# A change to a kernel

A Trainium2 kernel in Tile. Each change is traced through the code before it is run; then its result is given, and at the end why.

## The inputs

From the reference program:

~~~python
D_MODEL = 1024
BATCH = 1
SEQ = 256
DEPTH = 2
GRID_W = 64
CTX_LEN = 256
N_MIXERS = 2
EPS = 1e-6
NA_HEADS = 16
NA_HEAD_DIM = D_MODEL // NA_HEADS
WIN_H = 8
WIN_W = 16
HG_HEADS = 8
HG_EXPAND = 128
HG_FDIM = HG_HEADS * HG_EXPAND
HG_HEAD_V = D_MODEL // HG_HEADS
CHUNK = 64
D_FF = -(-(8 * D_MODEL) // (3 * 256)) * 256
N_NA_LAYERS = (DEPTH + 1) // 2
N_HG_LAYERS = DEPTH // 2
kernel_name = 'hybrid_na_hgrn2_dit_block'
_drawn_inputs = setup_inputs
def setup_inputs(seed: int = 0) -> dict:
    key = jax.random.key(seed)
    ks = jax.random.split(key, 20)
    f32 = jnp.float32
    def w(k, shape, fan_in):
        return jax.random.normal(k, shape, f32) * fan_in ** -0.5
    def gain(k, shape):
        return 1.0 + 0.02 * jax.random.normal(k, shape, f32)
    return {
        'x': jax.random.normal(ks[0], (BATCH, SEQ, D_MODEL), f32),
        'c': jax.random.normal(ks[1], (BATCH, D_MODEL), f32),
        'ctx': jax.random.normal(ks[2], (BATCH, CTX_LEN, D_MODEL), f32),
        'c_ctx': jax.random.normal(ks[3], (D_MODEL,), f32),
        'ada_w': w(ks[4], (DEPTH, D_MODEL, 6 * D_MODEL), D_MODEL),
        'ada_b': 0.02 * jax.random.normal(ks[5], (DEPTH, 6 * D_MODEL), f32),
        'norm1_g': gain(ks[6], (DEPTH, D_MODEL)),
        'norm2_g': gain(ks[7], (DEPTH, D_MODEL)),
        'na_w_qkv': w(ks[8], (N_NA_LAYERS, D_MODEL, 3 * D_MODEL), D_MODEL),
        'na_w_o': w(ks[9], (N_NA_LAYERS, D_MODEL, D_MODEL), D_MODEL),
        'na_q_gain': gain(ks[10], (N_NA_LAYERS, NA_HEAD_DIM)),
        'na_k_gain': gain(ks[11], (N_NA_LAYERS, NA_HEAD_DIM)),
        'na_rpb': 0.2 * jax.random.normal(ks[12], (N_NA_LAYERS, NA_HEADS, 2 * WIN_H - 1, 2 * WIN_W - 1), f32),
        'hg_w_in': w(ks[13], (N_HG_LAYERS, D_MODEL, 3 * HG_FDIM + 2 * D_MODEL), D_MODEL),
        'hg_lower': 0.5 * jax.random.normal(ks[14], (DEPTH, 2, HG_FDIM), f32),
        'hg_norm_g': gain(ks[15], (N_HG_LAYERS, HG_HEAD_V)),
        'hg_w_o': w(ks[16], (N_HG_LAYERS, D_MODEL, D_MODEL), D_MODEL),
        'ffn_w_in': w(ks[17], (DEPTH, D_MODEL, 2 * D_FF), D_MODEL),
        'ffn_w_out': w(ks[18], (DEPTH, D_FF, D_MODEL), D_FF),
    }
def setup_inputs(seed=0):
    import zlib
    import numpy as np
    out = dict(_drawn_inputs(seed))
    spreads = {}
    factors = {'norm1_g': 6.269,
     'norm2_g': 2.964,
     'na_q_gain': 8.0,
     'na_k_gain': 8.0,
     'na_rpb': 7.759,
     'hg_lower': 5.12,
     'hg_norm_g': 7.36}
    for name, (base, spread) in spreads.items():
        noise = np.random.default_rng([zlib.crc32(name.encode()), seed]).standard_normal(out[name].shape)
        drawn = base * np.exp(spread * noise) if base else spread * noise
        out[name] = jnp.asarray(drawn.astype(out[name].dtype))
    for name, factor in factors.items():
        out[name] = (out[name] * factor).astype(out[name].dtype)
    return out
~~~

## The kernel

This version passes the check below. Parts that the changes do not touch are left out, as marked.

~~~python
from contextlib import ExitStack
import concourse.bass as bass
import concourse.tile as tile
from concourse import mybir
from concourse.masks import make_identity
from concourse._compat import with_exitstack
F32 = mybir.dt.float32
F32R = mybir.dt.float32r
I32 = mybir.dt.int32
U8 = mybir.dt.uint8
AF = mybir.ActivationFunctionType
ALU = mybir.AluOpType
AX = mybir.AxisListType
P = 128
T = 512
D = 1024
KT = D // P
DFF = 2816
NFF = DFF // P
NH = 16
DH = 64
HG = 8
EPS = 1e-6
NEG = -1e30
MAGIC = float(0x5F3759DF)
LAT = slice(0, 256)
CTX = slice(256, 512)
HALVES = ((0, LAT), (1, CTX))
FFN_ADA = ((0, 5), (1, 1), (1, 0), (1, 2), (1, 4), (1, 3))
def cap(ap, off, dims):
    return bass.AP(ap.tensor, ap.offset + off, [list(ap.ap[0])] + [list(d) for d in dims])
class Block:
    def __init__(self, ctx, tc, ins, out):
        self.ctx, self.tc, self.nc, self.out = ctx, tc, tc.nc, out
        for k, v in ins.items():
            setattr(self, "in_" + k, v)
        self.const = self.pool(ctx, "const", 1)
        self.wpool = self.pool(ctx, "wpool", 2)
        self.apool = self.pool(ctx, "apool", 2)
        self.spool = self.pool(ctx, "spool", 2)
        self.psum = ctx.enter_context(tc.tile_pool(name="psum", bufs=2, space=bass.MemoryType.PSUM))
    def pool(self, ctx, name, bufs):
        return ctx.enter_context(self.tc.tile_pool(name=name, bufs=bufs, reuse_waits="tile"))
    def bank(self, tag="mm"):
        return self.psum.tile([P, T], F32, tag=tag, name=tag, bufs=3 if tag == "mm" else 2)
    def mm(self):
        return self.bank("mm")
    def mixed(self):
        self.turn = (getattr(self, "turn", -1) + 1) % 7
        return self.bank(("mm", "ax0", "ax1", "mm", "ax0", "ax1", "mm")[self.turn])
    def setup(self):
        nc, const = self.nc, self.const
        self.eps = const.tile([P, 1], F32, name="eps")
        nc.vector.memset(self.eps, EPS)
        warm = self.spool.tile([P, 1], F32, name="warm", tag="warm")
        nc.scalar.activation(warm, self.eps, AF.Sigmoid)
        self.ident = const.tile([P, P], F32, name="ident")
        make_identity(nc, self.ident)
        self.ones = const.tile([P, P], F32, name="ones")
        nc.gpsimd.memset(self.ones, 1.0)
        self.cs = const.tile([P, KT, 32], F32, name="cs")
        nc.gpsimd.memset(self.cs, 0.0)
        self.pick = const.tile([P, 2, 32], F32, name="pick")
# ... lines 64 to 66 left out
        with ExitStack() as ctx:
            ip = self.pool(ctx, "init", 1)
            crow = ip.tile([16, P], F32, name="crow")
            nc.scalar.dma_start(crow[0:8], self.in_c.rearrange("b (j p) -> (b j) p", p=P))
            nc.scalar.dma_start(crow[8:16], self.in_c_ctx.rearrange("(j p) -> j p", p=P))
            xt = ip.tile([P, 4, D], F32, name="xt")
# ... lines 73 to 75 left out
            rows = ip.tile([P, 2, P], F32, name="rows")
# ... lines 77 to 85 left out
            ss = ip.tile([P, 4], F32, name="ss")
            junk = ip.tile([P, D], mybir.dt.bfloat16, name="junk")
# ... lines 88 to 96 left out
            self.cols = const.tile([P, 2, P], F32, name="cols")
# ... lines 98 to 106 left out
            self.q_gain = const.tile([P, 1], F32, name="q_gain")
            nc.vector.tensor_scalar_mul(self.q_gain, c1[:, 33:34], -(DH**-0.5))
            self.k_gain = c1[:, 34:35]
            self.omlb = const.tile([P, 16], F32, name="omlb")
            self.nomlb = const.tile([P, 16], F32, name="nomlb")
# ... lines 112 to 114 left out
            self.mod = [const.tile([P, 6, KT, 2], F32, name=f"mod{l}") for l in range(2)]
            self.gs = [const.tile([P, 2, KT, 2], F32, name=f"gs{l}") for l in range(2)]
            self.x = [const.tile([P, T], F32, name=f"x{k}") for k in range(KT)]
            self.hh = [const.tile([P, T], F32R, name=f"hh{k}") for k in range(KT)]
            self.hl = [const.tile([P, T], F32R, name=f"hl{k}") for k in range(KT)]
            for k in range(KT):
                if k == 4:
                    yb = self.mixed()
                    for tt in range(4):
                        t = slice(tt * P, (tt + 1) * P)
                        dg = ip.tile([P, P], F32, name="dg")
                        nc.vector.tensor_scalar_mul(dg, self.ident, y[:, tt : tt + 1])
                        nc.tensor.matmul(yb[:, t], self.ones, dg, start=True, stop=True, skip_group_check=True)
                    y0 = ip.tile([P, T], F32, name="y0")
# ... lines 129 to 135 left out
            for i in range(3):
                pool, bufs = (self.wpool, 2) if i < 2 else (ip, 1)
                ws.append(
                    [pool.tile([P, KT, 256], dt, name=n, tag=n, bufs=bufs)
# ... lines 140 to 143 left out
            for qd in range(4):
# ... lines 145 to 154 left out
                if qd < 3:
                    self.ada_first(ip, qd + 1)
                for (raw, wh, wl), banks in zip(ws, self.early):
                    for tt in range(4):
                        i = tt % 2
                        self.toks(
                            banks[tt // 2][:, i * 256 : (i + 1) * 256], (wh, wl), tt, (2 * qd, 2 * qd + 1),
                            qd == 0 and i == 0, qd == 3 and i == 1,
                        )
    def masks(self):
        nc, const = self.nc, self.const
        self.lv = const.tile([P, 6, 32], U8, name="lv")
        with ExitStack() as ctx:
            mp = self.pool(ctx, "mp", 2)
            a = mp.tile([P, 32], I32, name="mka")
            b = mp.tile([P, 32], I32, name="mkb")
            nc.gpsimd.iota(a, pattern=[[1, 32]], base=0, channel_multiplier=0)
            nc.gpsimd.iota(b, pattern=[[0, 32]], base=0, channel_multiplier=1)
            nc.vector.tensor_scalar(b, b, 31, None, op0=ALU.bitwise_and)
            nc.vector.tensor_tensor(a, a, b, op=ALU.bitwise_xor)
            for lg in range(5):
                c = mp.tile([P, 32], I32, name="mkc")
                nc.vector.tensor_scalar(c, a, lg, None, op0=ALU.logical_shift_right)
                nc.vector.tensor_scalar(self.lv[:, lg], c, 1, None, op0=ALU.is_equal)
            nc.vector.tensor_scalar(self.lv[:, 5], a, 0, None, op0=ALU.is_equal)
    def ada_rows(self, tiles, cs=None):
        nc = self.nc
        cs = self.cs if cs is None else cs
        last = len(tiles) - 1 if isinstance(tiles, list) else KT - 1
        ps = self.psum.tile([P, T], F32, tag="ada", name="ada_ps", bufs=1)
        for k, w in enumerate(tiles):
            for j in range(4):
                nc.tensor.matmul(
# ... lines 188 to 195 left out
        row = self.spool.tile([P, 256], F32, name="ada_row", tag="ada_row", bufs=1)
        nc.vector.tensor_copy(row, ps[:, 0:256])
        for b in range(2):
            nc.tensor.transpose(ps[:, 256 + b * P : 256 + (b + 1) * P], row[:, b * P : (b + 1) * P], self.ident)
        return ps[:, 256:512]
    def ada_put(self, l, m, k0, nj, cols, j0):
        nc = self.nc
        mod = self.mod[l][:, m, k0 : k0 + 2 * nj]
        bias = self.ada_b[l][:, m * KT + k0 : m * KT + k0 + 2 * nj]
        nc.vector.tensor_tensor(
            mod.rearrange("p (j b) s -> p j b s", b=2),
            cap(cols, 32 * j0, [[32, nj], [P, 2], [1, 2]]),
            cap(bias, 0, [[2, nj], [1, 2], [0, 2]]),
            op=ALU.add,
        )
        if m in (1, 4):
            g = self.n1g[l] if m == 1 else self.n2g[l]
            nc.vector.scalar_tensor_tensor(
                self.gs[l][:, m // 4, k0 : k0 + 2 * nj],
                mod,
                1.0,
                cap(g, k0, [[1, 2 * nj], [0, 2]]),
                op0=ALU.add,
                op1=ALU.mult,
            )
    def ada_first(self, ip, qd):
        nc = self.nc
        ps = self.psum.tile([P, T], F32, tag="ada", name="ada_ps", bufs=1)
        for k in range(KT):
            w = ip.tile([P, 2, 256], F32, name="ada_first", bufs=18)
# ... lines 226 to 241 left out
        row = self.spool.tile([P, 256], F32, name="ada_row", tag="ada_row", bufs=1)[:, 0:P]
        nc.vector.tensor_copy(row, ps[:, 0:P])
        nc.tensor.transpose(ps[:, 256 : 256 + P], row, self.ident)
        for m in (1, 0):
            mod = self.mod[0][:, m, 2 * qd : 2 * qd + 2]
            nc.vector.tensor_tensor(
                mod,
                cap(ps[:, :], 256 + 64 * m, [[32, 2], [1, 2]]),
                cap(self.ada_b[0], m * KT + 2 * qd, [[1, 2], [0, 2]]),
                op=ALU.add,
            )
        nc.vector.scalar_tensor_tensor(
            self.gs[0][:, 0, 2 * qd : 2 * qd + 2], self.mod[0][:, 1, 2 * qd : 2 * qd + 2], 1.0,
            cap(self.n1g[0], 2 * qd, [[1, 2], [0, 2]]), op0=ALU.add, op1=ALU.mult,
        )
    def ada(self, l, params, pool=None):
        nc = self.nc
        for m in params:
            def tiles():
                for k in range(KT):
                    w = (pool or self.apool).tile([P, D], F32, name="ada_raw", tag="ada_raw")
                    nc.sync.dma_start(w, self.in_ada_w[l, k * P : (k + 1) * P, m * D : (m + 1) * D])
                    yield w
            self.ada_put(l, m, 0, 4, self.ada_rows(tiles()), 0)
    def ada_steps(self, l, params):
        nc = self.nc
        def pair(m, k):
            ws = []
            for e in range(2):
                w = self.apool.tile([P, D], F32, name="ada_raw", tag="ada_raw")
                nc.sync.dma_start(w, self.in_ada_w[l, (k + e) * P : (k + e + 1) * P, m * D : (m + 1) * D])
                ws.append(w)
            return ws
        todo = [(m, k) for m in params for k in range(0, KT, 2)]
        ws, turn = pair(*todo[0]), None
        yield
        for n, (m, k) in enumerate(todo):
            if k == 0:
                ps = self.psum.tile([P, T], F32, tag="ada", name="ada_ps", bufs=1)
            for e, w in enumerate(ws):
                for j in range(4):
                    nc.tensor.matmul(
                        ps[32 * j : 32 * j + 32, 0:256], self.cs[:, k + e, :], w[:, j * 256 : (j + 1) * 256],
                        start=(k + e == 0), stop=(k + e == KT - 1), tile_position=(0, 32 * j), skip_group_check=True,
                    )
            if n < len(todo) - 1:
                ws = pair(*todo[n + 1])
            if k == KT - 2:
                row = self.spool.tile([P, 256], F32, name="ada_row", tag="ada_row", bufs=1)
                nc.vector.tensor_copy(row, ps[:, 0:256])
                yield
                for b in range(2):
                    nc.tensor.transpose(ps[:, 256 + b * P : 256 + (b + 1) * P], row[:, b * P : (b + 1) * P], self.ident)
                self.ada_put(l, m, 0, 4, ps[:, 256:512], 0)
            else:
                yield
    def ada_aside(self, params, pool, eng=None):
        nc = self.nc
        eng = eng or nc.vector
        for l, m in params:
            ns = 1 if l == 1 and m > 1 else 2
            acc = [pool.tile([P, D], F32, name=f"ada_acc{s}", tag=f"ada_acc{s}", bufs=1) for s in range(ns)]
            for k in range(KT):
                w = self.apool.tile([P, D], F32, name="ada_raw", tag="ada_raw")
                nc.sync.dma_start(w, self.in_ada_w[l, k * P : (k + 1) * P, m * D : (m + 1) * D])
                for s in range(ns):
                    c = self.cs[:, k, s : s + 1]
                    if k == 0:
                        eng.tensor_scalar_mul(acc[s], w, c)
                    else:
                        eng.scalar_tensor_tensor(acc[s], w, c, acc[s], op0=ALU.mult, op1=ALU.add)
                if k < KT - 1:
                    yield
            self.ada_put(l, m, 0, 4, self.ada_rows(acc, self.pick), 0)
            yield
    def norm_begin(self):
        self.acc = self.spool.tile([P, T], F32, name="acc", tag="acc", bufs=1)
    def norm_add(self, k, r):
        nc = self.nc
        if k == 0:
            nc.scalar.square(self.acc[:, r], self.x[k][:, r])
            if r.start == 0:
                warm = self.spool.tile([P, 1], F32, name="warm", tag="warm")
                nc.scalar.activation(warm, self.acc[:, 0:1], AF.Abs_reciprocal_sqrt, bias=self.eps, scale=1.0)
            return
        sq = self.spool.tile([P, 256], F32, name="sq", tag="sq")
        nc.scalar.square(sq, self.x[k][:, r])
        if k < KT - 1:
            nc.vector.tensor_tensor(self.acc[:, r], self.acc[:, r], sq, op=ALU.add)
        else:
            self.sq_last = sq
    def norm_end(self, l, which, s, r):
        nc = self.nc
        ps = self.mixed()[:, 0:256]
        nc.tensor.matmul(ps, self.ones, self.acc[:, r], start=True, stop=False)
        nc.tensor.matmul(ps, self.ones, self.sq_last, start=False, stop=True)
        y = self.spool.tile([P, 256], F32, name="rs_y", tag="rs_y")
        z = self.spool.tile([P, 256], F32, name="rs_z", tag="rs_z", bufs=1)
        nc.scalar.activation(y, ps, AF.Abs_reciprocal_sqrt, bias=self.eps, scale=1.0 / D)
# ... lines 341 to 343 left out
        for k in range(KT):
            self.modulate(l, which, k, s, r, y)
    def modulate(self, l, which, k, s, r, y):
        nc = self.nc
        t = self.spool.tile([P, 256], F32, name="ht", tag="ht")
        sh = self.mod[l][:, 3 * which, k, s : s + 1]
        nc.vector.scalar_tensor_tensor(
            t, self.x[k][:, r], self.gs[l][:, which, k, s : s + 1], y, op0=ALU.mult, op1=ALU.mult
        )
        nc.scalar.activation(self.hh[k][:, r], t, AF.Identity, bias=sh, scale=1.0)
        nc.vector.scalar_tensor_tensor(
            self.hl[k][:, r], t, sh, self.hh[k].bitcast(F32)[:, r], op0=ALU.add, op1=ALU.subtract
        )
    def weights_in_ctx(self, ap):
        nc = self.nc
        raw = self.wpool.tile([P, KT, 256], F32, name="w_raw", tag="w_raw")
        nc.sync.dma_start(raw, ap.rearrange("(k p) c -> p k c", p=P))
        for k in range(KT):
            nc.scalar.copy(self.hh[k][:, CTX], raw[:, k])
            nc.vector.tensor_tensor(
                self.hl[k][:, CTX], raw[:, k], self.hh[k].bitcast(F32)[:, CTX], op=ALU.subtract
            )
        return [t[:, CTX] for t in self.hh], [t[:, CTX] for t in self.hl]
    def weights(self, ap, pieces=4, pool=None):
        nc = self.nc
        nk = ap.shape[0] // P
        raw = self.wpool.tile([P, KT, 256], F32, name="w_raw", tag="w_raw")[:, 0:nk]
        wh, wl = [
            pool.tile([P, nk, 256], F32R, name=n + "_own", tag=n + "_own")
            if pool
            else self.wpool.tile([P, KT, 256], F32R, name=n, tag=n)
            for n in ("w_hi", "w_lo")
        ]
        nc.sync.dma_start(raw, ap.rearrange("(k p) c -> p k c", p=P))
        cuts = [nk * i // pieces for i in range(pieces + 1)]
        for a, b in zip(cuts[:-1], cuts[1:]):
            self.split(wh, wl, raw, slice(a, b))
        return wh, wl
    def split(self, wh, wl, raw, ks):
        self.nc.scalar.copy(wh[:, ks], raw[:, ks])
        self.nc.vector.tensor_tensor(wl[:, ks], raw[:, ks], wh.bitcast(F32)[:, ks], op=ALU.subtract)
    def prod(self, out, pairs, start=True, stop=True):
        n = len(pairs)
        for i, ((lh, ll), (rh, rl)) in enumerate(pairs):
            for j, (a, b) in enumerate(((lh, rh), (lh, rl), (ll, rh))):
                self.nc.tensor.matmul(
                    out,
                    a,
                    b,
                    start=(start and i == 0 and j == 0),
                    stop=(stop and i == n - 1 and j == 2),
                    skip_group_check=True,
                )
    def feat(self, out, w, m, r):
        wh, wl = w
        c = slice(m * P, (m + 1) * P)
        self.prod(out, [((wh[:, k, c], wl[:, k, c]), (self.hh[k][:, r], self.hl[k][:, r])) for k in range(KT)])
    def toks(self, out, w, tt, ks=range(KT), start=True, stop=True):
        wh, wl = w
        t = slice(tt * P, (tt + 1) * P)
        self.prod(out, [((self.hh[k][:, t], self.hl[k][:, t]), (wh[:, k], wl[:, k])) for k in ks], start, stop)
    def rsqrt(self, u):
        nc = self.nc
        n = u.shape[1]
        y = self.spool.tile([P, n], F32, name=f"rq_y{n}", tag=f"rq_y{n}")
        b = self.spool.tile([P, n], F32, name=f"rq_b{n}", tag=f"rq_b{n}")
        nc.vector.tensor_scalar(y.bitcast(I32), u.bitcast(I32), -0.5, MAGIC, op0=ALU.mult, op1=ALU.add)
        for _ in range(3):
            nc.vector.tensor_tensor(b, y, y, op=ALU.mult)
            nc.vector.scalar_tensor_tensor(b, b, -0.5, u, op0=ALU.mult, op1=ALU.mult)
            nc.vector.scalar_tensor_tensor(y, b, 1.5, y, op0=ALU.add, op1=ALU.mult)
        return y
    def residual(self, l, which, m, s, r, ps):
        g = self.mod[l][:, 2 + 3 * which, m, s : s + 1]
        self.nc.vector.scalar_tensor_tensor(
            self.x[m][:, r], ps, g, self.x[m][:, r], op0=ALU.mult, op1=ALU.add
        )
    def in_order(self, first):
        ins = [i for i in self.nc.cur_bb.bb.instructions[first:] if i.engine == mybir.EngineType.PE]
        for i, j in zip(ins[:-1], ins[1:]):
            self.tc.add_manual_dep(
                j, i.name, mybir.DependencyInfo(mybir.DependencyClass.NoSync, mybir.DependencyReason.DATA),
                reason="in_order",
            )
    def na(self):
        nc = self.nc
        ctx = ExitStack()
        np_ = self.pool(ctx, "na", 2)
        oh = [np_.tile([P, T], F32R, name=f"oh{k}", bufs=1) for k in range(KT)]
        ol = [np_.tile([P, T], F32R, name=f"ol{k}", bufs=1) for k in range(KT)]
        self.ql = [self.spool.tile([P, T], F32R, name="ql0", tag="acc", bufs=1), np_.tile([P, T], F32R, name="ql1", bufs=1)]
        for a in range(2):
            nc.gpsimd.memset(self.ql[a][64 - 64 * a : 128 - 64 * a].bitcast(F32), 0.0)
        wq = self.in_na_w_qkv[0]
        first = len(nc.cur_bb.bb.instructions)
        banks = {(0, i, b): self.early[i][b] for i in range(3) for b in range(2)}
        done = {}
        blocks = [(g, i) for g in range(1, 4) for i in (2, 0, 1)]
        loaded = {}
        def load(n):
            if n < len(blocks):
                g, i = blocks[n]
                loaded[n] = self.weights(wq[:, i * D + g * 256 : i * D + (g + 1) * 256])
        def pieces():
            load(0)
            for n, (g, i) in enumerate(blocks):
                for tt in range(4):
                    if tt % 2 == 0:
                        banks[g, i, tt // 2] = self.mm()
                    self.toks(banks[g, i, tt // 2][:, tt % 2 * 256 : tt % 2 * 256 + 256], loaded[n], tt)
                    if tt == 0:
                        load(n + 1)
                    yield
            yield from self.ada_steps(0, (2, 4, 3))
        steps = pieces()
        def fill(n):
            for _ in range(n):
                next(steps, None)
        def normed(g, i, b):
            if b == 0:
                done[g, i] = np_.tile([P, 4, 256], F32, name=f"qk_{i}", tag=f"qk_{i}", bufs=1)
            ps = banks[g, i, b]
            sq = np_.tile([P, 8, DH], F32, name="qk_sq", tag="qk_sq", bufs=1)
            pv = ps.rearrange("p (h d) -> p h d", d=DH)
            nc.scalar.square(sq, pv)
            ss = np_.tile([P, 8], F32, name="qk_ss", tag="qk_ss")
            nc.vector.reduce_sum(ss, sq, axis=AX.X)
            nc.vector.tensor_scalar(ss, ss, 1.0 / DH, EPS, op0=ALU.mult, op1=ALU.add)
            y = self.rsqrt(ss)
            nc.vector.tensor_tensor(
                done[g, i][:, 2 * b : 2 * b + 2].rearrange("p i (h d) -> p (i h) d", d=DH),
                pv,
                cap(y[:, :], 0, [[1, 8], [0, DH]]),
                op=ALU.mult,
            )
        def values(g, b):
            if b == 0:
                done[g, 2] = np_.tile([P, 4, 256], F32, name="v", tag="v")
            nc.scalar.copy(done[g, 2][:, 2 * b : 2 * b + 2].rearrange("p i c -> p (i c)"), banks[g, 2, b])
        for i in range(2):
            for b in range(2):
                normed(0, i, b)
        for b in range(2):
            values(0, b)
        fill(2)
        pair = [self.na_pair(np_, pr, done, oh, ol) for pr in range(2 * 4)]
        next(pair[0])
        values(1, 0)
        fill(2)
        values(1, 1)
        for g in range(4):
            one, two = pair[2 * g : 2 * g + 2]
            next(one)
            fill(2)
            next(one)
            fill(2)
            next(two)
            next(one)
            if g < 3:
                for b in range(2):
                    normed(g + 1, 0, b)
            fill(1)
            next(one, None)
            fill(1)
            if g < 3:
                normed(g + 1, 1, 0)
            next(two)
            fill(2)
            if g < 3:
                normed(g + 1, 1, 1)
            next(two)
            fill(1)
            if g < 3:
                next(pair[2 * g + 2])
            next(two)
            fill(1)
            next(two, None)
            if g < 2:
                values(g + 2, 0)
            fill(2)
            if g < 2:
                values(g + 2, 1)
        assert next(steps, steps) is steps
        self.in_order(first)
        self.norm_begin()
        for mc in range(4):
            w = self.weights(self.in_na_w_o[0][:, mc * 256 : (mc + 1) * 256])
            ps = [self.mm() for _ in range(2)]
            for rs in ((slice(0, T),),) if mc < 3 else ((LAT,), (CTX,)):
                for r in rs:
                    for m in range(2):
                        cc = slice(m * P, (m + 1) * P)
                        self.prod(
                            ps[m][:, r],
                            [((w[0][:, k, cc], w[1][:, k, cc]), (oh[k][:, r], ol[k][:, r])) for k in range(KT)],
                        )
                        for s, h in HALVES:
                            if r.start <= h.start < r.stop:
                                self.residual(0, 0, 2 * mc + m, s, h, ps[m][:, h])
                                self.norm_add(2 * mc + m, h)
                    if r.stop == 256 or r.start == 256:
                        self.norm_end(0, 1, r.start // 256, r)
        ctx.close()
    def na_pair(self, np_, pr, done, oh, ol):
        nc = self.nc
        g, j = pr // 2, pr % 2
        qn, v = [done[g, i] for i in range(2)], done[g, 2]
        tb = np_.tile([P, 12 * 64 + 256], F32, name="tb", tag="tb")
        tv = tb[:, 0:768].rearrange("p (a w) -> p a w", w=64)
        nc.gpsimd.memset(tb[:, 768:1024], 0.0)
        rpb = self.in_na_rpb
        for u in range(2):
            q = slice(64 * u, 64 * u + 64)
            for a in range(2):
                off = (2 * pr + a) * 465 + (4 + u) * 31 - 48
# ... lines 559 to 562 left out
        for u in range(2):
            q = slice(64 * u, 64 * u + 64)
            nc.gpsimd.affine_select(
                out=tv[q, :, 0:48], in_=tv[q, :, 0:48], pattern=[[0, 12], [1, 48]], base=8 - 63,
                channel_multiplier=1, compare_op=ALU.is_ge, fill=-NEG,
            )
            nc.gpsimd.affine_select(
                out=tv[q, :, 16:64], in_=tv[q, :, 16:64], pattern=[[0, 12], [-1, 48]], base=63 + 7 - 16,
                channel_multiplier=-1, compare_op=ALU.is_ge, fill=-NEG,
            )
        tps = [self.bank(f"ax{which}") for which in range(2)]
        for which in range(2):
            for tt in range(4):
                nc.tensor.transpose(
                    tps[which][:, tt * P : (tt + 1) * P], qn[which][:, tt, j * P : (j + 1) * P], self.ident
                )
        back = [[P, 4], [-1, P]]
        qs, ks = [], []
        for a in range(2):
            own, other = slice(64 * a, 64 * a + 64), slice(64 - 64 * a, 128 - 64 * a)
            qa = np_.tile([P, T], F32R, name=f"qs{a}", tag=f"qs{a}", bufs=1)
            ka = np_.tile([P, T], F32R, name=f"ks{a}", tag=f"ks{a}", bufs=1)
# ... lines 585 to 589 left out
            for half in (own, other):
                nc.scalar.activation(cap(qa[half], P - 1, back), src, AF.Copy, scale=self.q_gain[own])
            nc.vector.scalar_tensor_tensor(
                cap(self.ql[a][own], P - 1, back), src, self.q_gain[own], cap(qa.bitcast(F32)[own], P - 1, back),
                op0=ALU.mult, op1=ALU.subtract,
            )
            qs.append(qa)
            ks.append(ka)
        yield
        def scores(ps, a, q, kr):
            t = slice(q * P, (q + 1) * P)
            nc.tensor.matmul(ps, qs[a][:, t], ks[a][:, kr], start=True, stop=False, skip_group_check=True)
            nc.tensor.matmul(ps, self.ql[a][:, t], ks[a][:, kr], start=False, stop=True, skip_group_check=True)
        def softmax(src, p, neg, a):
            l = np_.tile([P, 1], F32, name="sm_l", tag=f"sm_l{a}")
            nc.scalar.activation(p, src, AF.Exp, bias=neg, scale=-1.0, accum_out=l)
            nc.vector.reciprocal(l, l)
            nc.vector.tensor_scalar_mul(p, p, l)
        pl = [np_.tile([P, 4, 256], F32, name="pt_l", tag=f"pt_l{a}", bufs=1) for a in range(2)]
        pc = [np_.tile([P, 2, 256], F32, name="pt_c", tag=f"pt_c{a}", bufs=1) for a in range(2)]
        both = [(i, a) for i in range(2) for a in range(2)]
        sbs, ms = {}, {}
        for i, a in both:
            ps = self.bank(f"ax{a}")
            scores(ps, a, i, slice(0, T))
            sb = np_.tile([P, T], F32, name="sb", tag=f"sb{a}")
            m = np_.tile([P, 1], F32, name="sm_m", tag=f"sm_m{a}")
            st = a * 384 + (2 - 2 * i) * 64
            nc.vector.tensor_tensor_reduce(
                out=sb.rearrange("p (a b) -> p a b", a=2),
                in0=ps.rearrange("p (a b) -> p a b", a=2),
                in1=cap(tb[:, :], st, [[768 - st, 2], [1, 256]]),
                op0=ALU.add, op1=ALU.min, scale=1.0, scalar=3e38, accum_out=m,
            )
            sbs[i, a], ms[i, a] = sb, m
        for i, a in both:
            softmax(sbs[i, a], sbs[i, a], ms[i, a], a)
        yield
        for i, a in both:
            tp = self.bank(f"ax{a}")
            for kt in range(4):
                nc.tensor.transpose(tp[:, kt * P : (kt + 1) * P], sbs[i, a][:, kt * P : (kt + 1) * P], self.ident)
            dst = cap(pl[a][:, 0], i * P + P - 1, [[256, 4], [-1, P]])
            src = tp.rearrange("p (k q) -> p k q", q=P)
            if i == 0:
                nc.scalar.copy(dst, src)
            else:
                nc.vector.tensor_copy(dst, src)
        sbc = []
        for a in range(2):
# ... lines 640 to 642 left out
            sb = np_.tile([P, 2, 256], F32, name="sbc", tag=f"sb{a}")
            m = np_.tile([P, 2], F32, name="sm_mc", tag=f"sm_mc{a}")
            nc.vector.tensor_reduce(m, ps.rearrange("p (i k) -> p i k", i=2), axis=AX.X, op=ALU.min)
            for i in range(2):
                softmax(ps[:, i * 256 : (i + 1) * 256], sb[:, i], m[:, i : i + 1], a)
            sbc.append(sb)
        yield
        for a in range(2):
            tp = self.bank(f"ax{a}")
# ... lines 652 to 656 left out
            nc.scalar.copy(
                cap(pc[a][:, 0], P - 1, [[256, 2], [P, 2], [-1, P]]), tp.rearrange("p (k i q) -> p k i q", k=2, i=2)
            )
        yield
        o = self.bank("ax0")
        for part, n, k0 in ((pl, 4, 0), (pc, 2, 2)):
            q = slice(128 * k0, 128 * k0 + 256)
            for kt in range(n):
                for a in range(2):
# ... lines 666 to 670 left out
                    )
        nc.scalar.copy(oh[pr], o)
        nc.vector.tensor_tensor(ol[pr], o, oh[pr].bitcast(F32), op=ALU.subtract)
    def ffn(self, l, r, splits, mid_bufs, after=None, aside=None):
        nc = self.nc
        ctx = ExitStack()
        fp = self.pool(ctx, f"ffn{l}", 2)
        steps = aside(fp) if aside else iter(())
        n = r.stop - r.start
        halves = [h for h in HALVES if h[1].start < r.stop]
        wi, wo = self.in_ffn_w_in[l], self.in_ffn_w_out[l]
        f0 = 0
        for si, nff in enumerate(splits):
            mid = []
            for fc in range(f0, f0 + nff, 2):
                pieces = 8 if fc == 0 else 4
                wa = self.weights(wi[:, fc * P : fc * P + 256], pieces)
                wu = self.weights(wi[:, DFF + fc * P : DFF + fc * P + 256], pieces)
                banks = [(self.mixed()[:, 0:n], self.mixed()[:, 0:n]) for _ in range(2)]
                for h in [h for _, h in halves] if fc == 0 and n == T else [r]:
                    for m in range(2):
                        self.feat(banks[m][0][:, h], wa, m, h)
                        self.feat(banks[m][1][:, h], wu, m, h)
                for m in range(2):
                    pa, pu = banks[m]
                    sa = fp.tile([P, n], F32, name="sa", tag="sa")
                    nc.scalar.activation(sa, pa, AF.Silu)
                    nc.vector.tensor_tensor(sa, sa, pu, op=ALU.mult)
                    mh = fp.tile([P, n], F32R, name="mid_h", tag="mid_h", bufs=mid_bufs)
                    ml = fp.tile([P, n], F32R, name="mid_l", tag="mid_l", bufs=mid_bufs)
                    nc.scalar.copy(mh, sa)
                    nc.vector.tensor_tensor(ml, sa, mh.bitcast(F32), op=ALU.subtract)
                    mid.append((mh, ml))
                for _ in range(3):
                    next(steps, None)
            last = si == len(splits) - 1
            for mc in range(4):
                ps = [self.mixed()[:, 0:n] for _ in range(2)]
                nb = -(-nff // KT)
                cuts = [nff * i // nb for i in range(nb + 1)]
                blocks = list(zip(cuts[:-1], cuts[1:]))
                def block(k0, k1, pool=None):
                    return self.weights(
                        wo[(f0 + k0) * P : (f0 + k1) * P, mc * 256 : (mc + 1) * 256], pool=pool
                    )
                def part(k0, k1, w, m, c):
                    cc = slice(m * P, (m + 1) * P)
                    self.prod(
                        ps[m][:, c],
                        [((w[0][:, i - k0, cc], w[1][:, i - k0, cc]), (mid[i][0][:, c], mid[i][1][:, c]))
                         for i in range(k0, k1)],
                        start=(k0 == 0), stop=(k1 == nff),
                    )
                if last and mc == 3 and n == T:
                    ws = [block(*b, fp) for b in blocks]
                    for s, c in halves:
                        for m in range(2):
                            for b, w in zip(blocks, ws):
                                part(*b, w, m, c)
                            self.residual(l, 1, 2 * mc + m, s, c, ps[m][:, c])
                            after(2 * mc + m, s, c)
                else:
                    for b in blocks:
                        w = block(*b)
                        for m in range(2):
                            part(*b, w, m, slice(0, n))
                    for m in range(2):
                        for s, c in halves:
                            self.residual(l, 1, 2 * mc + m, s, c, ps[m][:, c])
                            if last:
                                after(2 * mc + m, s, c)
                for _ in range(2):
                    next(steps, None)
            f0 += nff
        assert next(steps, steps) is steps
        ctx.close()
    def hgrn(self):
        nc = self.nc
        self.masks()
        yctx, ctx = ExitStack(), ExitStack()
        yp = self.pool(yctx, "hy", 1)
        gp = self.pool(ctx, "hg", 2)
        self.zeros = gp.tile([P, 256], F32, name="zeros", bufs=1)
        nc.gpsimd.memset(self.zeros, 0.0)
        yh = [yp.tile([P, 256], F32R, name=f"yh{k}") for k in range(HG)]
        yl = [yp.tile([P, 256], F32R, name=f"yl{k}") for k in range(HG)]
        wi = self.in_hg_w_in[0]
        for hp in range(4):
            def wblock(i):
                return self.weights(wi[:, i * D + hp * 256 : i * D + (hp + 1) * 256])
            f = [[None, None], [None, None]]
            for d in range(2):
                w = wblock(3 + d)
                banks = [self.mm() for _ in range(2)]
                for r in (LAT, CTX) if hp == 0 and d == 0 else (slice(0, T),):
                    for m in range(2):
                        self.feat(banks[m][:, r], w, m, r)
                for m in range(2):
                    sg = gp.tile([P, T], F32, name=f"sg{d}", tag=f"sg{d}")
                    nc.scalar.activation(sg, banks[m], AF.Sigmoid, scale=-1.0)
                    f[m][d] = sg
            def project(i):
                w = wblock(i)
                if i == 1:
                    v = gp.tile([P, 4, 256], F32, name="hv", tag="hv")
                    for b in range(2):
                        ps = self.mm()
                        for j in range(2):
                            self.toks(ps[:, j * 256 : (j + 1) * 256], w, 2 * b + j)
                        nc.scalar.copy(v[:, 2 * b : 2 * b + 2].rearrange("p i c -> p (i c)"), ps)
                    return v
                ps = self.mm()
                for m in range(2):
                    self.feat(ps[:, m * 256 : (m + 1) * 256], w, m, LAT)
                t = gp.tile([P, T], F32, name=f"qg{i}", tag=f"qg{i}")
# ... lines 786 to 795 left out
            for m in range(2):
# ... lines 797 to 800 left out
                yy = gp.tile([P, 256], F32, name="yy", tag="yy")
# ... lines 802 to 810 left out
        for mc in range(4):
# ... lines 812 to 819 left out
            def part(k, m, start, stop):
                cc = slice(m * P, (m + 1) * P)
                self.prod(banks[m], [((wh[k][:, cc], wl[k][:, cc]), (yh[k], yl[k]))], start, stop)
# ... lines 823 to 836 left out
    def hgrn_head(self, gp, h, m, sg, v, q):
        nc = self.nc
        xq = gp.tile([P, 4, 256], F32, name="xq", tag="xq")
        kc = gp.tile([P, 2, 256], F32, name="kc", tag="kc")
        fl = gp.tile([P, 2, T], F32, name="fl", tag="fl")
# ... lines 842 to 846 left out
        ks = gp.tile([P, 256], F32, name="ks", tag="ks")
# ... lines 848 to 851 left out
        wt = gp.tile([P, 2, 256], F32, name="wt", tag="wt")
# ... lines 853 to 868 left out
        kt = gp.tile([P, 4, P], F32, name="kt", tag="kt")
# ... lines 870 to 878 left out
        st = gp.tile([P, 2, P], F32, name="st", tag="st")
        nc.scalar.copy(st.rearrange("p d c -> p (d c)"), sp[:, 0:256])
        yield None
        dc = gp.tile([P, 2, 32], F32, name="dc", tag="dc")
        x0 = xq[:, 0]
        def within(lvb, lhs, rhs):
            for i in range(2):
                for j in range(4):
                    n = 4 * i + j
                    nc.tensor.matmul(
                        lvb[32 * j : 32 * j + 32, i * 32 : (i + 1) * 32], lhs[:, 32 * n : 32 * n + 32], rhs(n),
                        start=True, stop=True, tile_position=(0, 32 * j), skip_group_check=True,
                    )
        def merge(mk, lvb):
            nc.vector.copy_predicated(
                out=dc,
                mask=self.lv[:, mk : mk + 1, :].broadcast_to([P, 2, 32]),
                data=lvb.rearrange("p (a b) -> p a b", a=2),
            )
# ... lines 898 to 905 left out
        for lg in range(7):
# ... lines 907 to 909 left out
            if lg < 6:
                km = gp.tile([P, 256], F32, name="km", tag=f"km{m}", bufs=1)
# ... lines 912 to 940 left out
            nt = gp.tile([P, 2, 2 * nb], F32, name=f"tot{lg}", tag=f"tot{lg}")
# ... lines 942 to 948 left out
        at = gp.tile([P, 2, 256], F32, name="at", tag="at")
# ... lines 950 to 961 left out
        ss = gp.tile([P, 2], F32, name="o_ss", tag="o_ss")
        sq = gp.tile([P, 2, P], F32, name="o_sq", tag="o_sq", bufs=1)
# ... lines 964 to 968 left out
        else:
            y = gp.tile([P, 2], F32, name="o_y", tag="o_y")
            b = gp.tile([P, 2], F32, name="o_b", tag="o_b")
# ... lines 972 to 975 left out
        on = gp.tile([P, 256], F32, name="on", tag="on")
# ... lines 977 to 979 left out
    def finish(self, ctx):
        nc = self.nc
        op = self.pool(ctx, "outp", 2)
        self.osb = [op.tile([P, 2, T], F32, name="osb", tag="osb") for _ in range(2)]
# ... lines 984 to 998 left out
    def run(self):
        nc = self.nc
        self.setup()
        self.na_and_ada()
    def na_and_ada(self):
        self.na()
        def after(mt, s, c):
            if mt == 0 and s == 0:
                self.norm_begin()
            self.norm_add(mt, c)
            if mt == KT - 1:
                self.norm_end(1, 0, s, c)
        self.ffn(0, slice(0, T), (12, 10), 14, after, lambda pool: self.ada_aside(FFN_ADA, pool))
        self.hgrn()
        with ExitStack() as ctx:
            self.ffn(1, LAT, (NFF,), NFF, self.finish(ctx))
_NAMES = ['x', 'c', 'ctx', 'c_ctx', 'ada_w', 'ada_b', 'norm1_g', 'norm2_g', 'na_w_qkv', 'na_w_o', 'na_q_gain',
          'na_k_gain', 'na_rpb', 'hg_w_in', 'hg_lower', 'hg_norm_g', 'hg_w_o', 'ffn_w_in', 'ffn_w_out']
@with_exitstack
def hybrid_block_kernel(ctx: ExitStack, tc: tile.TileContext, *args):
    Block(ctx, tc, dict(zip(_NAMES, args[:-1])), args[-1]).run()
_INS = _NAMES
_OUTS = [((1, 256, 1024), 'float32')]
def kernel(**inputs):
# ... lines 1023 to 1029 left out
    for name in _INS:
# ... lines 1031 to 1034 left out
        args.append(nc.dram_tensor(f"in_{name}_dram", a.shape, _mybir.dt.from_np(a.dtype), kind="ExternalInput").ap())
    for i, (shape, dtype) in enumerate(_OUTS):
        dt = _mybir.dt.from_np(_np.dtype(dtype))
        args.append(nc.dram_tensor(f"out_{i}_dram", shape, dt, kind="ExternalOutput").ap())
# ... lines 1039 to 1044 left out
~~~

## The check

Each version is built for the chip and then run in the instruction-level simulator with its race detector on. The run must end, and the outputs must be finite and agree with the reference within bounds. A version can fail by a data race, a semaphore race, a deadlock, NaN or inf, wrong values, a read of memory that it has not written, or a refusal by the build. The simulator fills memory that was never written with NaN and refuses most reads of bytes that still belong to an earlier tile. Tile gives a tile its slot at its first write; tiles of one tag take their slots in the order in which the code first writes them, while other ready work may be reordered; a deadlock over slots is found when the kernel is built. The race detector takes semaphore waits and drains, with what follows from them, as order. Queue order serves between TensorE's matmuls and transposes, except in the row-tile case below; on another engine it does not order a compute instruction's write after an earlier compute instruction's read, whatever the distance. It also counts as data races, when nothing orders them, two engines on one PSUM bank and 32-partition quadrant, reads included; two matmuls from different row tiles of one tiling mode into one bank and quadrant; and two Pool instructions in which different Q7 cores both read or both write the same 16 partitions, the cores being counted from each operand's start partition. A wait on an engine's compute instruction covers its earlier compute instructions. Most reads of SBUF or PSUM bytes last written under another tensor's name are refused, padding included.

## Change 1, to the kernel above

~~~diff
--- before.py
+++ after.py
@@ -402,11 +402,15 @@
         wh, wl = w
         t = slice(tt * P, (tt + 1) * P)
         self.prod(out, [((self.hh[k][:, t], self.hl[k][:, t]), (wh[:, k], wl[:, k])) for k in ks], start, stop)
-    def rsqrt(self, u):
+    def rsqrt(self, u, pool=None):
         nc = self.nc
         n = u.shape[1]
-        y = self.spool.tile([P, n], F32, name=f"rq_y{n}", tag=f"rq_y{n}")
-        b = self.spool.tile([P, n], F32, name=f"rq_b{n}", tag=f"rq_b{n}")
+        y, b = [
+            pool.tile([P, 32], F32, name=f"rq_{x}", tag=f"rq_{x}", bufs=1)[:, 0:n]
+            if pool
+            else self.spool.tile([P, n], F32, name=f"rq_{x}{n}", tag=f"rq_{x}{n}")
+            for x in "yb"
+        ]
         nc.vector.tensor_scalar(y.bitcast(I32), u.bitcast(I32), -0.5, MAGIC, op0=ALU.mult, op1=ALU.add)
         for _ in range(3):
             nc.vector.tensor_tensor(b, y, y, op=ALU.mult)
@@ -444,6 +448,16 @@
             if n < len(blocks):
                 g, i = blocks[n]
                 loaded[n] = self.weights(wq[:, i * D + g * 256 : i * D + (g + 1) * 256])
+        outs = {}
+        def wo_weights(mc):
+            return self.weights(self.in_na_w_o[0][:, mc * 256 : (mc + 1) * 256])
+        def out_sums(mc, m, r, ks):
+            w, cc = outs[mc][0], slice(m * P, (m + 1) * P)
+            self.prod(
+                outs[mc][1 + m][:, r],
+                [((w[0][:, k, cc], w[1][:, k, cc]), (oh[k][:, r], ol[k][:, r])) for k in ks],
+                ks[0] == 0, ks[-1] == KT - 1,
+            )
         def pieces():
             load(0)
             for n, (g, i) in enumerate(blocks):
@@ -454,89 +468,105 @@
                     if tt == 0:
                         load(n + 1)
                     yield
-            yield from self.ada_steps(0, (2, 4, 3))
+            for mc, m in ((0, 0), (0, 1), (1, 0)):
+                if m == 0:
+                    outs[mc] = [wo_weights(mc)]
+                outs[mc].append(self.mm())
+                for ks in (range(3), range(3, 6)):
+                    out_sums(mc, m, slice(0, T), ks)
+                    yield
         steps = pieces()
         def fill(n):
             for _ in range(n):
                 next(steps, None)
-        def normed(g, i, b):
-            if b == 0:
-                done[g, i] = np_.tile([P, 4, 256], F32, name=f"qk_{i}", tag=f"qk_{i}", bufs=1)
-            ps = banks[g, i, b]
-            sq = np_.tile([P, 8, DH], F32, name="qk_sq", tag="qk_sq", bufs=1)
-            pv = ps.rearrange("p (h d) -> p h d", d=DH)
-            nc.scalar.square(sq, pv)
-            ss = np_.tile([P, 8], F32, name="qk_ss", tag="qk_ss")
-            nc.vector.reduce_sum(ss, sq, axis=AX.X)
+        def normed(g, which):
+            todo = [(i, b) for i in which for b in range(2)]
+            n = 8 * len(todo)
+            ss = np_.tile([P, 32], F32, name="qk_ss", tag="qk_ss", bufs=1)[:, 0:n]
+            for e, (i, b) in enumerate(todo):
+                if b == 0:
+                    done[g, i] = np_.tile([P, 4, 256], F32, name=f"qk_{i}", tag=f"qk_{i}", bufs=1)
+                sq = np_.tile([P, 8, DH], F32, name="qk_sq", tag="qk_sq", bufs=1)
+                nc.scalar.square(sq, banks[g, i, b].rearrange("p (h d) -> p h d", d=DH))
+                nc.vector.reduce_sum(ss[:, 8 * e : 8 * e + 8], sq, axis=AX.X)
             nc.vector.tensor_scalar(ss, ss, 1.0 / DH, EPS, op0=ALU.mult, op1=ALU.add)
-            y = self.rsqrt(ss)
-            nc.vector.tensor_tensor(
-                done[g, i][:, 2 * b : 2 * b + 2].rearrange("p i (h d) -> p (i h) d", d=DH),
-                pv,
-                cap(y[:, :], 0, [[1, 8], [0, DH]]),
-                op=ALU.mult,
-            )
+            y = self.rsqrt(ss, np_)
+            for e, (i, b) in enumerate(todo):
+                nc.vector.tensor_tensor(
+                    done[g, i][:, 2 * b : 2 * b + 2].rearrange("p i (h d) -> p (i h) d", d=DH),
+                    banks[g, i, b].rearrange("p (h d) -> p h d", d=DH),
+                    cap(y[:, :], 8 * e, [[1, 8], [0, DH]]),
+                    op=ALU.mult,
+                )
         def values(g, b):
             if b == 0:
                 done[g, 2] = np_.tile([P, 4, 256], F32, name="v", tag="v")
             nc.scalar.copy(done[g, 2][:, 2 * b : 2 * b + 2].rearrange("p i c -> p (i c)"), banks[g, 2, b])
-        for i in range(2):
-            for b in range(2):
-                normed(0, i, b)
+        normed(0, (0, 1))
         for b in range(2):
             values(0, b)
-        fill(2)
+        fill(3)
         pair = [self.na_pair(np_, pr, done, oh, ol) for pr in range(2 * 4)]
         next(pair[0])
-        values(1, 0)
-        fill(2)
-        values(1, 1)
+        fill(1)
+        for b in range(2):
+            values(1, b)
+        fill(1)
+        aside = self.ada_steps(0, (2, 4, 3))
         for g in range(4):
             one, two = pair[2 * g : 2 * g + 2]
             next(one)
-            fill(2)
+            fill(1)
+            if g > 0:
+                next(aside)
+            fill(1)
             next(one)
-            fill(2)
+            fill(2 if 0 < g < 3 else 1)
             next(two)
             next(one)
             if g < 3:
-                for b in range(2):
-                    normed(g + 1, 0, b)
-            fill(1)
+                normed(g + 1, (0,))
+                fill(1)
+            if g > 0:
+                next(aside)
             next(one, None)
             fill(1)
+            next(two)
+            fill(1)
+            if g > 0:
+                next(aside)
+            fill(1)
             if g < 3:
-                normed(g + 1, 1, 0)
+                normed(g + 1, (1,))
             next(two)
-            fill(2)
-            if g < 3:
-                normed(g + 1, 1, 1)
+            fill(1)
+            if g > 0:
+                next(aside)
             next(two)
             fill(1)
             if g < 3:
                 next(pair[2 * g + 2])
-            next(two)
-            fill(1)
             next(two, None)
-            if g < 2:
-                values(g + 2, 0)
             fill(2)
             if g < 2:
-                values(g + 2, 1)
+                for b in range(2):
+                    values(g + 2, b)
+            if g == 0:
+                next(aside)
         assert next(steps, steps) is steps
+        assert next(aside, aside) is aside
         self.in_order(first)
         self.norm_begin()
         for mc in range(4):
-            w = self.weights(self.in_na_w_o[0][:, mc * 256 : (mc + 1) * 256])
-            ps = [self.mm() for _ in range(2)]
+            if mc > 1:
+                outs[mc] = [wo_weights(mc), self.mm(), self.mm()]
+            elif mc == 1:
+                outs[mc].append(self.mm())
+            ps = outs[mc][1:]
             for rs in ((slice(0, T),),) if mc < 3 else ((LAT,), (CTX,)):
                 for r in rs:
                     for m in range(2):
-                        cc = slice(m * P, (m + 1) * P)
-                        self.prod(
-                            ps[m][:, r],
-                            [((w[0][:, k, cc], w[1][:, k, cc]), (oh[k][:, r], ol[k][:, r])) for k in range(KT)],
-                        )
+                        out_sums(mc, m, r, range(6 if 2 * mc + m < 3 else 0, KT))
                         for s, h in HALVES:
                             if r.start <= h.start < r.stop:
                                 self.residual(0, 0, 2 * mc + m, s, h, ps[m][:, h])
~~~

### Trace

1. The hunks in order.
   - `rsqrt` gains `pool`; with a pool, `y` and `b` become `[P, 32]` tiles `rq_y`/`rq_b`, bufs=1, sliced to `n`.
   - `outs`, `wo_weights` and `out_sums` are new: partial output projections reading `oh[k]`, `ol[k]`.
   - `pieces()` ends in six projection steps instead of `ada_steps`; each `(mc, m)` takes an `mm` bank.
   - `normed(g, which)` batches the rsqrt over 16 or 32 columns.
   - The schedule of `fill`, `next(one)`, `next(two)`, `values` and the separate generator `aside` is rewritten.
   - The final loop uses prebuilt `outs` and sums only the remaining `k`.

2. `rsqrt`. `ss` is `[P, 32]` sliced to 32 columns for group 0 (2 × 2 × 8) and to 16 otherwise. The reduces write `8*e` to `8*e+8`, so all `n` columns are written before `tensor_scalar` reads them. The first write of `y` goes through `y.bitcast(I32)`, and `b` is written by `y*y` before it is read. `cap(y[:, :], 8 * e, ...)` spans 8 columns and ends at `n`. Single buffers only make the next call wait for this call's readers, which are emitted earlier. No unwritten column is read here.

3. Do the new `normed` calls read banks already projected? The step number decides. `pieces()` gives 9 blocks × 4 = 36 steps, then 3 × 2 = 6, so 42. Block `n` occupies steps 4n+1 to 4n+4.
   - Before the loop: `fill(3)`, `fill(1)`, `values(1, b)`, `fill(1)`. At `values(1, b)` four steps have run, which is block 0 = (1, 2). Five have run at loop entry.
   - g=0: 6, 7, then `fill(1)` 8, `normed(1, (0,))` needs block 1 (5–8). Then 9, 10, 11, 12, and `normed(1, (1,))` needs block 2 (9–12). Then 13, 14, and `fill(2)` gives 15, 16; `values(2, b)` needs block 3 (13–16).
   - g=1: 17, 18, then 19, 20 by the `2 if 0 < g < 3` arm; block 4 ends at 20. Then 21, 22, 23, 24; block 5 ends at 24. Then 25, 26, 27, 28; block 6 ends at 28.
   - g=2: 29, 30, 31, 32 before `normed(3, (0,))` (block 7). Then 33, 34, 35, 36 before `normed(3, (1,))` (block 8).

   Every consumer comes exactly when its block is complete, which also supports the count.

4. Generator trips. `na_pair` prints four `yield` lines, so `oh[pr]` and `ol[pr]` are written on the fifth `next`, after the last `yield`: `nc.scalar.copy(oh[pr], o)`. `one` gets one early `next`, three plain ones and `next(one, None)`: five. `two` gets four plain ones and `next(two, None)`: five. The passing version also gave each five, so no yield is hidden in the omitted lines of that function.

5. Question: are `oh[0..5]` written before the partial projections read them? Step 37 runs `out_sums(0, 0, ..., range(3))`, reading `oh[0..2]`; step 38 runs `range(3, 6)`, reading `oh[3..5]`. In g=2, `one` is pair 4 and `two` is pair 5. After `normed(3, (1,))` the code reads:
   - `next(two)`, the third; `fill(1)` is step 37. Pairs 0 to 2 are finished. Good.
   - `next(aside)`, then `next(two)`, the fourth, stopping at the last `yield`.
   - `fill(1)` is step 38: it emits matmuls with moving operands `oh[3]`, `oh[4]`, `oh[5]` and their `ol`.
   - `next(pair[6])`, and only then `next(two, None)`, which emits the copy into `oh[5]` and the subtract into `ol[5]`.

   `oh[3]` came at the end of g=1 and `oh[4]` at `next(one, None)` of g=2. But `oh[5]` and `ol[5]` are read one `fill` before their only writer is traced.

6. Can anything earlier have written `oh[5]`? It is `np_.tile([P, T], F32R, name=f"oh{k}", bufs=1)`, a tile of its own tag, and no memset touches it. The only printed writers of `oh` and `ol` are the two lines at the end of `na_pair`, indexed by `pr`. Dependencies follow traced order, so the later copy becomes a write after a read and does not supply the read. `in_order(first)` also chains the PE instructions in traced order, putting the step-38 matmuls before the matmuls of pair 5's `o`. Reordering therefore cannot rescue it. The read finds a tile that has had no first write.

7. The remaining projection steps. Steps 39 and 40 follow `next(two, None)` of g=2, so `range(3, 6)` for (0, 1) sees a written `oh[5]`. In g=3, 41 and 42 serve (1, 0), and later fills fall on an exhausted generator with a default. The total is 50 against 42, so `assert next(steps, steps) is steps` holds.

8. `aside`: 12 (m, k) pairs give one initial and 12 further yields, 13. The calls are one at g=0 and four in each of g=1, 2, 3, also 13. The assert's `next` runs the last transposes and `ada_put`, then meets the end. This closes exactly.

9. PSUM `mm` banks (three slots). Step 37's bank waits for earlier block banks, whose readers in `normed` and `values` are already traced. (0, 0), (0, 1), (1, 0) then hold three slots. The final loop finishes mc=0, freeing two by `residual`, before mc=1's `mm()` is written. Partial sums stay alone in their banks: `start` comes only at `ks[0] == 0`, where the first matmul clears the written bits over the bank, which is how the Trainium skill's PSUM page says a group begins. The final ranges start at 6 for the three prepared sums and at 0 for the rest. No deadlock appears.

10. Weighing: the single finding is step 38's read of `oh[5]` and `ol[5]` before their first write, certain on every schedule since both dependencies and the PE chain follow the traced order. It should be reported as a read of unwritten memory, whether when the tile without a slot is met or on the simulator's fill; NaN in the sums would be its consequence. A refusal by the build is the lesser alternative.

Verdict before the run: it reads memory that it has not written, or goes out of bounds (chance of passing: 4 in 100).

### Result

The version read memory that it had not written, or went out of bounds.

~~~text
RuntimeError: Attempt to read data for sbuf tensor oh5_868 (id: 122) accessed memory that's potentially conflicting with
  - xt_93 (line 72, id: 13)
~~~

## Trying a fix

Trace step 5 found this fault. The message's oh5_868 (id 122) is that unwritten `oh[5]`; xt_93 (line 72, id 13) is the setup tile whose bytes still lie there. The cure is to trace step 38 after `next(two, None)`, which writes `oh[5]` and `ol[5]`.

~~~diff
--- before.py
+++ after.py
@@ -544,9 +544,8 @@
                 next(aside)
             next(two)
-            fill(1)
             if g < 3:
                 next(pair[2 * g + 2])
             next(two, None)
-            fill(2)
+            fill(3)
             if g < 2:
                 for b in range(2):
~~~

Step 38 now follows the fifth trip of pair 5, so `oh[3]` to `oh[5]` and their `ol` are written. The moved step leaves 16, 28 and 40 steps traced by the ends of g=0, 1 and 2, so `values` still sees complete banks and `mm` slots are freed in time. No tile is added. The remaining risk is a second fault that the stopped run hid. Chance of passing: 90 in 100.

The patched version passed the check.

The run confirms that with step 38 after `next(two, None)` the version passes; it was not run on a chip. The patch cures the fault and keeps the early projections. It gives up the filler between pair 5's last two trips. It moves the same `fill(1)` in g=0 and g=1 as well, where those steps read no `oh`; a condition on g=2 would have been enough. That narrower form was not run.

## Why change 1 failed

A tile's read must be traced after the line that first writes it: Tile takes dependencies in traced order, so a later write cannot supply an earlier read. The check's rules add that most reads of bytes still belonging to an earlier tile are refused, as this matmul's read of `oh[5]` was. Before the change `pieces()` ended in `ada_steps`, which reads no `oh`, and every product that reads `oh` followed the loop. By the code, a chip's matmuls would take leftover bytes into the projection (not run).

The trace in hindsight. Step 5 decided it, and step 6 closed the escapes. The counts of steps 3, 7 and 8 hold on a recount: 42 steps against 50 offered, and 13 `aside` yields against 13 calls. Step 4 infers that `na_pair`'s omitted lines hide no yield, and the runs fit that. Step 10 named the outcome rightly but not its form: it expected the report when a tile without a slot is met or on the simulator's fill, with a build refusal less likely. The run instead refused the read, because the bytes still belonged to an earlier tile. The patched version passed, so no second fault showed.

To carry over. When generator-driven work that reads tiles produced by other generators is rescheduled, number every `next` and `fill`, and check that each consuming step comes after every `next` that writes the bytes it reads.
